# A change to a kernel

A Trainium2 kernel in raw Bass. Each change is traced through the code before it is run; then its result is given, and at the end why.

## The inputs

From the reference program:

~~~python
D_MODEL = 1024
BATCH = 1
SEQ = 1024
DEPTH = 1
CHUNK = 64
BLOCK = 128
N_META = 16
FRONT = BLOCK
META_START = FRONT - N_META
N_MIXERS = 3
SB_DIM = 128
SB_HEADS = D_MODEL // SB_DIM
DIFF_DIM = 128
DIFF_HEADS = D_MODEL // (2 * DIFF_DIM)
SWA_DIM = 64
SWA_Q_HEADS = D_MODEL // SWA_DIM
SWA_KV_HEADS = SWA_Q_HEADS // 8
SWA_GROUP = SWA_Q_HEADS // SWA_KV_HEADS
WINDOW = 128
WINDOW_CHUNKS = WINDOW // CHUNK
D_FF = 2816
ROPE_THETA = 10000.0
RMS_EPS = 1e-5
NEG = -1e30
HI = lax.Precision.HIGHEST
kernel_name = "hybrid_stickbreak_diff_swa_macaron"
_drawn_inputs = setup_inputs
def setup_inputs(seed: int = 0) -> dict:
    key = jax.random.key(seed)
    ks = jax.random.split(key, 19)
    n_sb = len(range(0, DEPTH, N_MIXERS))
    n_diff = len(range(1, DEPTH, N_MIXERS))
    n_swa = len(range(2, DEPTH, N_MIXERS))
    def normal(k, shape, scale):
        return scale * jax.random.normal(k, shape, jnp.float32)
    def gain(k, shape):
        return 1.0 + 0.02 * jax.random.normal(k, shape, jnp.float32)
    swa_cols = (SWA_Q_HEADS + 2 * SWA_KV_HEADS) * SWA_DIM
    return {
        "x": normal(ks[0], (BATCH, SEQ, D_MODEL), 1.0),
        "meta_tokens": normal(ks[1], (N_META, D_MODEL), 1.0),
        "ffn1_norm": gain(ks[2], (DEPTH, D_MODEL)),
        "ffn1_w_in": normal(ks[3], (DEPTH, D_MODEL, 2 * D_FF), D_MODEL ** -0.5),
        "ffn1_w_out": normal(ks[4], (DEPTH, D_FF, D_MODEL), D_FF ** -0.5),
        "mix_norm": gain(ks[5], (DEPTH, D_MODEL)),
        "ffn2_norm": gain(ks[6], (DEPTH, D_MODEL)),
        "ffn2_w_in": normal(ks[7], (DEPTH, D_MODEL, 2 * D_FF), D_MODEL ** -0.5),
        "ffn2_w_out": normal(ks[8], (DEPTH, D_FF, D_MODEL), D_FF ** -0.5),
        "sb_w_qkv": normal(ks[9], (n_sb, D_MODEL, 3 * SB_HEADS * SB_DIM), D_MODEL ** -0.5),
        "sb_w_o": normal(ks[10], (n_sb, SB_HEADS * SB_DIM, D_MODEL), D_MODEL ** -0.5),
        "diff_w_qkv": normal(ks[11], (n_diff, D_MODEL, 3 * DIFF_HEADS * 2 * DIFF_DIM), D_MODEL ** -0.5),
        "diff_lambda": normal(ks[12], (n_diff, 4, DIFF_DIM), 0.1),
        "diff_subln": gain(ks[13], (n_diff, 2 * DIFF_DIM)),
        "diff_w_o": normal(ks[14], (n_diff, DIFF_HEADS * 2 * DIFF_DIM, D_MODEL), D_MODEL ** -0.5),
        "swa_w_qkv": normal(ks[15], (n_swa, D_MODEL, swa_cols), D_MODEL ** -0.5),
        "swa_sinks": normal(ks[16], (n_swa, SWA_Q_HEADS), 0.5),
        "swa_w_o": normal(ks[17], (n_swa, SWA_Q_HEADS * SWA_DIM, D_MODEL), D_MODEL ** -0.5),
        "final_norm": gain(ks[18], (D_MODEL,)),
    }
def setup_inputs(seed=0):
    import zlib
    import numpy as np
    out = dict(_drawn_inputs(seed))
    spreads = {}
    factors = {'meta_tokens': 3.045,
     'ffn1_norm': 6.193,
     'mix_norm': 4.176,
     'ffn2_norm': 8.0,
     'final_norm': 2.901}
    for name, (base, spread) in spreads.items():
        noise = np.random.default_rng([zlib.crc32(name.encode()), seed]).standard_normal(out[name].shape)
        drawn = base * np.exp(spread * noise) if base else spread * noise
        out[name] = __import__('jax').numpy.asarray(drawn.astype(out[name].dtype))
    for name, factor in factors.items():
        out[name] = (out[name] * factor).astype(out[name].dtype)
    return out
~~~

## The kernel

This version passes the check below. Parts that the changes do not touch are left out, as marked.

~~~python
from contextlib import ExitStack
import concourse.bass as bass
from concourse import mybir
F32 = mybir.dt.float32
F32R = mybir.dt.float32r
ALU = mybir.AluOpType
ACT = mybir.ActivationFunctionType
P = 128
BANK = 512
FRAMES, META, D_MODEL = 1024, 16, 1024
TOKENS = FRAMES + META
KT = D_MODEL // P
D_FF = 2816
FF_PAIRS = D_FF // (2 * P)
FF_TILES = D_FF // P
HK = KT // 2
HEADS = 8
EPS = 1e-5
Q_SCALE = float(P) ** -0.5
NEG = -1e30
ALL_CHUNKS = [(c * 260, 260) for c in range(4)]
FRAME_CHUNKS = [(0, BANK), (BANK, BANK)]
FFN1, QKV, FFN2 = range(3)
HALF = (TOKENS // 2, TOKENS // 2, FRAMES // 2)
UNIT_CHUNKS = (2, 2, 1)
BLOCKS = (FF_TILES, 3 * HEADS // 2, FF_TILES)
UNITS = tuple(blocks - 1 for blocks in BLOCKS)
PRODUCTS = 7
TARGETS = "abcdadc"
SLOT_OF = (0, 1, 2, 3, 4, 5, 3)
UNIT_BANKS = ({"a": 0, "b": 6, "c": 2, "d": 4}, {"a": 4, "b": 0, "c": 6, "d": 2}, {"a": 1, "b": 2, "c": 3, "d": 5})
NORM_BANKS = ((6, 4), (0, 2), (2, 4))
# ... lines 33 to 43 stand in the diff
SLOT_FREE = {2: 5, 1: 6, 5: 7, 3: 8}
FIRST_WEIGHTS = (0, 4, 2, 1, 5, 3)
def hi_count(v, k):
    return SPLIT.index(v) * HK + k + 1
def over(u, v):
    return PRODUCTS * u + (MADE.index(v) if isinstance(u, int) and u == 0 else v) + 1
META_TILE = FRAMES // P
X_TILES = [range(0, 5), range(5, META_TILE + 1)]
TILES = META_TILE + 1
PAIR_ORDER = (3, 2, 1, 0)
BLOCK_STEPS = {6: [(6, 9)], 7: [(7, 9)], 4: [(4, 6), (6, 9)], 5: [(5, 9)],
               2: [(2, 5), (5, 9)], 3: [(3, 5), (5, 9)], 0: [(0, 3), (3, 6), (6, 9)], 1: [(1, 5), (5, 9)]}
STEPS = [(b, t0, t1) for pair in PAIR_ORDER for b in (2 * pair, 2 * pair + 1) for t0, t1 in BLOCK_STEPS[b]]
S = len(STEPS)
PAIRS = len(PAIR_ORDER)
ROW_AT, ROW_TILES = (0, 9 * P, 17 * P), (9, 8, 4)
ROW_OF = {6: 2, 7: 0, 4: 1, 5: 2, 2: 0, 3: 1, 0: 0, 1: 1}
BETA_AT = (7736, 2688, 3088)
# ... lines 62 to 74 left out
    return STEPS[s][2] == TILES
def pair_of(s):
    return PAIR_ORDER.index(STEPS[s][0] // 2)
def odd(s):
    return STEPS[s][0] % 2
def before(s):
    return s - 3 if s >= 3 else (-2, -1, -3)[s]
def row_before(s):
    row = ROW_OF[STEPS[s][0]]
    same = [t for t in range(S) if ROW_OF[STEPS[t][0]] == row and STEPS[t][0] != STEPS[s][0]]
    earlier = [t for t in same if t < s]
    return earlier[-1] if earlier else max(same) - S
MIX_SLOTS = [max(s for s in range(S) if pair_of(s) == place) + W_LAG for place in range(PAIRS)]
VT_HI_SLOTS = [s + 1 for s in VT_SLOTS]
V_PARTS = len(VT_ROUNDS) + 1
VT_NEEDED = (2, 3, 3, 4)
def score_at(s):
    return P if step_cols(s)[1] < 2 * P else 0
O_ORDER = [(1, dt) for dt in range(KT)] + [(0, dt) for dt in (4, 5, 0, 1, 2, 3, 6, 7)]
O_BANKS = (6, 7, 0, 1)
RING_FREE, INPUT_FREE, LATE_INPUT_FREE = 10, 12, 14
def wait(engine, semaphore, value):
    if isinstance(value, int) and value <= 0:
        return
    engine.wait_ge(semaphore, value)
def build(nc, x, meta, gains_in, w1_in, w1_out, w2_in, w2_out, w_qkv, w_o, g_final, out):
    ctx = ExitStack()
    with ctx:
        def sbuf(name, shape, dtype):
            return ctx.enter_context(nc.sbuf_tensor(name, shape, dtype))
        def sem(name):
            return ctx.enter_context(nc.semaphore(name))
        h = sbuf("h", [P, KT, TOKENS], F32)
        def plain(name, at, cols):
# ... lines 109 to 115 stand in the diff
        mask = sbuf("mask", [P, 3 * P], F32R)
        ident = sbuf("ident", [P, P], F32)
        ones = sbuf("ones", [P, P], F32)
        gains = sbuf("gains", [P, 3, KT], F32)
        stats = sbuf("stats", [P, KT, 4], F32)
        eps = sbuf("eps", [P, 1], F32)
        zero = sbuf("zero", [P, 1], F32)
        psum = ctx.enter_context(nc.psum_tensor("psum", [P, 8, BANK], F32))
        hidden_dram = nc.dram_tensor("hidden", (FF_TILES * P, TOKENS), F32).ap()
        qkv_dram = nc.dram_tensor("qkv", (3 * HEADS * P, META + TOKENS), F32).ap()[:, META:]
        def piece(arena, at, *dims):
            size = 1
            for n in dims:
                size *= n
            flat = arena[:, at:at + size]
            if len(dims) == 2:
                return flat.rearrange("p (a b) -> p a b", a=dims[0])
            if len(dims) == 3:
                return flat.rearrange("p (a b c) -> p a b c", a=dims[0], b=dims[1])
            if len(dims) == 4:
                return flat.rearrange("p (a b c d) -> p a b c d", a=dims[0], b=dims[1], c=dims[2])
            return flat
        def banks(n, at):
            if UNIT_CHUNKS[n] == 1:
                return psum[:, at, 0:HALF[n]]
            return psum[:, at:at + 2, 0:HALF[n] // 2]
        def flat(n, ap):
            return ap if UNIT_CHUNKS[n] == 1 else ap.rearrange("p (c w) -> p c w", c=UNIT_CHUNKS[n])
# ... lines 144 to 152 stand in the diff
            return banks(n, UNIT_BANKS[n][name])
        sq_half = [piece(scratch, 4112, 2, HALF[n]) for n in range(3)]
        raw_gu = piece(scratch, 0, 2, KT, P)
        a11, a12 = raw_gu[:, 0, 0:HK], raw_gu[:, 0, HK:KT]
        a21, a22 = raw_gu[:, 1, 0:HK], raw_gu[:, 1, HK:KT]
        s3 = piece(scratch, 2048, HK, P)
        s2 = piece(scratch, 2560, HK, P)
        xy, c22, g0, g1, u0 = (scratch[:, 3072 + 520 * j:3072 + 520 * (j + 1)] for j in range(5))
        raw_d = piece(scratch, 0, 2, D_MODEL)
        raw_h = piece(scratch, 5672, 2, TOKENS)
        rows = [scratch[:, at:at + tiles * P] for at, tiles in zip(ROW_AT, ROW_TILES)]
        beta = [scratch[:, at:at + cols] for at, cols in zip(BETA_AT, (BANK, 400, 400))]
        raw_v = piece(scratch, 3592, TOKENS)
        raw_k = piece(scratch, 5672, TOKENS)
        raw_q = piece(scratch, 6712, FRAMES)
        raw_wo = [piece(scratch, at, HEADS, P) for at in (5672, 6712)]
        out_tiles = piece(scratch, 0, 4, D_MODEL)
        gain_row = piece(scratch, 4096, D_MODEL)
        square_out = piece(scratch, 6144, 2, BANK)
        ring = piece(arena, 0, 6, 2, HK, P)
        def region(j):
            at = 6 * 1024 + (PRODUCTS - 1 - j) * 4160
            return arena[:, at:at + 4160]
        def inputs(n, j):
            return region(REGION_OF[n][j])[:, 0:2 * HK * HALF[n]].rearrange("p (a k t) -> p a k t", a=2, k=HK)
# ... lines 178 to 189 left out
        def row_part(s, at, n):
            row = ROW_OF[STEPS[s][0]]
            at -= (TILES - ROW_TILES[row]) * P
            return rows[row][:, at:at + n]
# ... lines 194 to 199 left out
        norms = [{name: sem(f"norm{n}_{name}") for name in
                  ("squared", "summed", "root", "rstd", "un", "hi", "lo", "lo_pool")} for n in range(3)]
        ffns = [{name: sem(f"ffn{n}_{name}") for name in
                 ("p_loaded", "p_hi", "p_lo", "p_used", "p_gate", "p_up", "w_loaded", "mixed", "w_hi", "w_lo", "used", "x_copied", "y", "w", "c22", "c21", "c12",
# ... lines 204 to 220 left out
        o_grouped, o_added = sem("o_grouped"), sem("o_added")
# ... lines 222 to 232 left out
        def lo_made(engine, n, v, k):
            if v in LO_BY_DVE[n]:
                engine.wait_ge(norms[n]["lo"], HK * LO_BY_DVE[n].index(v) + k + 1)
            else:
                engine.wait_ge(norms[n]["lo_pool"], HK * LO_BY_POOL[n].index(v) + k + 1)
        block = ctx.enter_context(nc.Block())
        @block.sync
        def _(sp_eng):
            def load_x(t):
                rows = META if t == META_TILE else P
                src = meta[:, :] if t == META_TILE else x[t * P:(t + 1) * P, :]
                sp_eng.dma_start(x_tiles[0:rows, t, :], src).then_inc(x_loaded[t], 16)
# ... lines 245 to 255 left out
            def load_weights(n, u):
# ... lines 257 to 260 left out
                sp_eng.wait_ge(s["w_lo"], PRODUCTS * u - 2)
                sp_eng.dma_start(raw_gu[:, 1], up).then_inc(s["w_loaded"], 16)
            def store_plain(n):
                s, half = ffns[n], HALF[n]
                if n == QKV:
                    parts_of = (("p_gate", 1, 0, half, g0), ("p_up", 1, BLOCKS[QKV], half, u0),
                                ("p_gate", 2, 0, 0, c22), ("p_up", 2, BLOCKS[QKV], 0, g1))
                else:
                    parts_of = (("p_up", 1, 0, 0, u0), ("p_up", 2, 0, half, c22))
                for done, count, tile, begin, src in parts_of:
                    rows = (qkv_dram if n == QKV else hidden_dram)[tile * P:(tile + 1) * P, begin:begin + half]
                    sp_eng.wait_ge(s[done], count)
                    sp_eng.dma_start(rows, src[:, 0:half]).then_inc(s["stored"], 16)
            def store_hidden(n, u):
                s, half = ffns[n], HALF[n]
                rows = hidden_dram[bass.ds((u + 1) * P, P), :]
                sp_eng.wait_ge(s["hid0"], u + 1)
                sp_eng.dma_start(rows[:, 0:half], u0[:, 0:half]).then_inc(s["stored"], 16)
                sp_eng.wait_ge(s["hid1"], u + 1)
                sp_eng.dma_start(rows[:, half:2 * half], c22[:, 0:half]).then_inc(s["stored"], 16)
            def store_qkv(u):
                s, half = ffns[QKV], HALF[QKV]
                for done, tile, begin, src in (("silu0", 0, half, g0), ("c22", BLOCKS[QKV], 0, g1),
                                               ("c21", BLOCKS[QKV], half, u0), ("c12", 0, 0, c22)):
                    rows = qkv_dram[bass.ds((u + 1 + tile) * P, P), begin:begin + half]
                    sp_eng.wait_ge(s[done], u + 1)
                    sp_eng.dma_start(rows, src[:, 0:half]).then_inc(s["stored"], 16)
# ... lines 288 to 291 left out
            def load_hidden(n, i):
                s = ffns[n]
                rows = hidden_dram[bass.ds(i * (2 * P), 2 * P), 0:2 * HALF[n]].rearrange("(t p) d -> p t d", p=P)
                sp_eng.dma_start(raw_h[:, :, 0:2 * HALF[n]], rows).then_inc(s["h_loaded"], 16)
            def ffn(n):
# ... lines 297 to 302 left out
                sp_eng.wait_ge(s["w_lo"], PRODUCTS * (UNITS[n] - 1) + 5)
# ... lines 304 to 321 left out
            def load_k(hd):
                rows_of = qkv_dram[bass.ds((hd + HEADS) * P, P), :]
                frames, metas = rows_of[:, META:], rows_of[:, 0:META]
                wait(sp_eng, k_lo, 2 * hd)
                sp_eng.dma_start(raw_k[:, 0:FRAMES], frames).then_inc(k_loaded, 16)
                sp_eng.dma_start(raw_k[:, FRAMES:], metas).then_inc(k_loaded, 16)
            def load_q(hd):
                frames = qkv_dram[bass.ds(hd * P, P), META:]
                wait(sp_eng, q_lo, 2 * hd)
                sp_eng.dma_start(raw_q, frames).then_inc(q_loaded, 16)
            def load_v(hd):
                rows_of = qkv_dram[bass.ds((hd + 2 * HEADS) * P, P), :]
                frames, metas = rows_of[:, META:], rows_of[:, 0:META]
                wait(sp_eng, v_transposed, len(VT_ROUNDS) * hd)
# ... lines 336 to 363 left out
            load_plain(FFN2)
            ffn(FFN2)
# ... lines 366 to 373 left out
        def _(pool):
# ... lines 375 to 379 left out
                                    pattern=[[-1, P]], channel_multiplier=1).then_inc(const_set, 1)
            nc.gpsimd.affine_select(out=mask[:], in_=h[:, 0, 0:3 * P], compare_op=ALU.is_gt, fill=NEG, base=-P,
                                    pattern=[[1, 3 * P]], channel_multiplier=-1).then_inc(const_set, 1)
            pool.wait_ge(const_set, 4)
            nc.gpsimd.tensor_copy(ident_r[:], ident[:]).then_inc(const_set, 1)
            def weight_lo(n, v, count):
                slot, source = ring[:, SLOT_OF[v]], (a11, s2, a21, s3, a12, a22, s2)[v]
                pool.wait_ge(ffns[n]["w_hi"], count)
                nc.gpsimd.tensor_tensor(slot[:, 1], source, slot[:, 0].bitcast(F32), ALU.subtract)\
                    .then_inc(ffns[n]["w_lo"], 1)
            def plain_weights(n):
                for i, (half, up) in enumerate(PLAIN_SLOT):
                    slot = ring[:, PLAIN_SLOT[half, up]]
                    pool.wait_ge(ffns[n]["p_hi"], i + 1)
                    nc.gpsimd.tensor_tensor(slot[:, 1], (a11, a12, a21, a22)[2 * half + up],
                                            slot[:, 0].bitcast(F32), ALU.subtract).then_inc(ffns[n]["p_lo"], 1)
            def rows_lo(n, v):
                for k in range(HK):
                    ins = inputs(n, v)
                    pool.wait_ge(norms[n]["hi"], hi_count(v, k))
                    if (n, v, k) == (FFN2, 4, HK - 1):
                        pool.wait_ge(o_grouped, LATE_INPUT_FREE + 1)
                    nc.gpsimd.tensor_tensor(flat(n, ins[:, 1, k]), part(n, PART_OF[v], k),
                                            flat(n, ins[:, 0, k].bitcast(F32)), ALU.subtract)\
                        .then_inc(norms[n]["lo_pool"], 1)
            def units(n):
                s = ffns[n]
                def mix(out, in0, in1, op):
                    nc.gpsimd.tensor_tensor(out, in0, in1, op).then_inc(s["mixed"], 1)
                plain_weights(n)
                if n == FFN1:
                    rows_lo(n, 0)
                pool.wait_ge(s["w_loaded"], 32)
                mix(s3, a11, a21, ALU.subtract)
                pool.wait_ge(s["mixed"], 1)
                mix(a21, a21, a22, ALU.add)
                pool.wait_ge(s["mixed"], 2)
                mix(s2, a21, a11, ALU.subtract)
                weight_lo(n, 0, 1)
                weight_lo(n, 4, 2)
                if n != FFN1:
# ... lines 421 to 427 stand in the diff
                mix(s2, a12, s2, ALU.subtract)
                weight_lo(n, 5, 5)
                weight_lo(n, 3, 6)
                for at, v in enumerate((0, 6, 1, 2, 4, 5)):
                    weight_lo(n, v, 7 + at)
                with pool.Fori(1, UNITS[n] - 1) as u:
                    for at, v in enumerate((3, 0, 6, 1, 2, 4, 5)):
                        weight_lo(n, v, PRODUCTS * u + 6 + at)
            def last_weight_lo(n, v, count):
                slot = ring[:, SLOT_OF[v]]
                pool.wait_ge(ffns[n]["w_hi"], PRODUCTS * (UNITS[n] - 1) + count)
                nc.gpsimd.tensor_tensor(slot[:, 1], {3: s3, 6: s2}[v], slot[:, 0].bitcast(F32), ALU.subtract)\
                    .then_inc(ffns[n]["w_lo"], 1)
            def down(n):
                s, half = ffns[n], HALF[n]
                def down_lo(i, j):
                    pool.wait_ge(s["d_hi"], i + 1)
# ... lines 445 to 485 left out
            pool.wait_ge(ffns[QKV]["w_lo"], PRODUCTS * UNITS[QKV])
            nc.gpsimd.memset(scratch[:, 0:21 * P], 0.0).then_inc(const_set, 1)
# ... lines 488 to 491 left out
                for j in (1, 0):
                    head(2 * i + 2 - j, j)
            head(HEADS - 1, 1, last=True)
            for dt in range(2, KT):
                split_wo(dt)
            units(FFN2)
            down(FFN2)
        @block.scalar
        def _(act):
            def take_high(c):
                for t in X_TILES[c]:
                    cols = META if t == META_TILE else P
                    act.wait_ge(x_transposed, t + 1)
                    src = psum[:, 2 * (t % 2) + 1, :].rearrange("p (k c) -> p k c", k=4)[:, :, 0:cols]
                    nc.scalar.activation(h[:, 4:8, t * P:t * P + cols], src, ACT.Copy).then_inc(h_high, 1)
                act.wait_ge(h_high, X_TILES[c][-1] + 1)
                act.wait_ge(h_low, X_TILES[c][-1] + 1)
            def split_rows(n, v):
                for k in range(HK):
# ... lines 511 to 518 stand in the diff
                        .then_inc(norms[n]["hi"], 1)
            def norm_halves(n, tile_ready, orders=(range(KT), range(KT))):
                s, half = norms[n], HALF[n]
                def square(c, kt, m):
                    wait(act, s["summed"], m - 1)
                    nc.scalar.activation(sq_half[n][:, m % 2], h[:, kt, c * half:(c + 1) * half], ACT.Square)\
                        .then_inc(s["squared"], 1)
                def root(c):
                    act.wait_ge(s["summed"], KT * (c + 1))
                    sums = banks(n, NORM_BANKS[n][c])
                    nc.scalar.activation(sums, sums, ACT.Sqrt, scale=1.0 / D_MODEL, bias=eps[:, 0:1])\
                        .then_inc(s["root"], 1)
                nc.scalar.preload_act_table(ACT.Sqrt)
                if n == QKV:
                    plain_weights(n)
                    early_weights(n)
                for c in range(2):
                    for at, kt in enumerate(orders[c]):
                        if n == FFN2 and KT * c + at == RING_FREE + 1:
                            plain_weights(n)
                        if (n, c, at) in ((QKV, 1, KT - 2), (FFN2, 1, HK)):
                            split_rows(n, 0)
                        if (n, c, at) == (FFN2, 1, KT - 2):
                            early_weights(n)
                            split_rows(n, 4)
                        tile_ready(c, kt)
                        square(c, kt, KT * c + at)
                    if n == FFN1 and c == 0:
                        plain_weights(n)
                    if n == FFN1 and c == 1:
                        split_rows(n, 0)
                    root(c)
                if n != FFN2:
                    split_rows(n, 4)
                if n == FFN1:
                    early_weights(n)
            def weight_hi(n, v):
                source = (a11, s2, a21, s3, a12, a22, s2)[v]
                nc.scalar.activation(ring[:, SLOT_OF[v], 0], source, ACT.Copy).then_inc(ffns[n]["w_hi"], 1)
            def early_weights(n):
                act.wait_ge(ffns[n]["w_loaded"], 32)
                weight_hi(n, 0)
                weight_hi(n, 4)
            def plain_weights(n):
                s = ffns[n]
                if n == FFN2:
                    act.wait_ge(o_grouped, RING_FREE)
                act.wait_ge(s["p_loaded"], 32)
                for half, up in PLAIN_SLOT:
                    nc.scalar.activation(ring[:, PLAIN_SLOT[half, up], 0], (a11, a12, a21, a22)[2 * half + up], ACT.Copy)\
                        .then_inc(s["p_hi"], 1)
            def units(n):
                s, half = ffns[n], HALF[n]
                ffn, last_unit = n != QKV, UNITS[n] - 1
                def product_over(u, v):
# ... lines 574 to 583 stand in the diff
                    if ffn:
                        nc.scalar.activation(flat(n, g0[:, 0:half]), target(n, "a"), ACT.Silu).then_inc(s["silu0"], 1)
                    else:
                        act.wait_ge(s["stored"], 64 * u + 64)
                        nc.scalar.activation(flat(n, g0[:, 0:half])[:, ::-1, ::-1], target(n, "a"), ACT.Copy)\
                            .then_inc(s["silu0"], 1)
                def silu_second(u):
                    act.wait_ge(s["c12"], u + 1)
# ... lines 592 to 599 stand in the diff
                    else:
                        nc.scalar.activation(out[:, ::-1, ::-1], bank, ACT.Copy).then_inc(s["p_gate"], 1)
                def first_weight(v):
                    if SLOT_OF[v] in SLOT_FREE:
                        act.wait_ge(s["p_used"], SLOT_FREE[SLOT_OF[v]])
                    weight_hi(n, v)
                def first_unit():
                    split_rows(n, 7)
                    plain_gate(0)
                    split_rows(n, 6)
                    split_rows(n, 2)
# ... lines 611 to 622 stand in the diff
                    weight_hi(n, 0)
                    act.wait_ge(s["mixed"], 4)
                    product_over(0, 3)
                    weight_hi(n, 6)
                    act.wait_ge(s["mixed"], 7)
                    for v in (1, 2, 4, 5):
                        product_over(0, v)
                        weight_hi(n, v)
                    if ffn:
                        silu_second(0)
                def unit(u, last):
                    act.wait_ge(s["used"], PRODUCTS * u)
                    weight_hi(n, 3)
                    copy_x(u)
                    if not last:
                        act.wait_ge(s["w_loaded"], 32 * u + 64)
                        weight_hi(n, 0)
                    elif ffn:
# ... lines 641 to 662 left out
            def hidden_hi(n, i, j):
                s, half = ffns[n], HALF[n]
# ... lines 665 to 667 left out
            def down(n):
                s = ffns[n]
                downs = KT * (len(ALL_CHUNKS) if n == FFN1 else len(FRAME_CHUNKS))
                act.wait_ge(s["used"], PRODUCTS * (UNITS[n] - 1) + 4)
# ... lines 672 to 696 left out
            def split_wo(dt):
                if dt < 4:
                    act.wait_ge(scored, S * (HEADS - 1 if dt < 2 else HEADS))
                elif dt == 4:
# ... lines 701 to 705 left out
            def transposed_hi(t, hd):
# ... lines 707 to 709 left out
                wait(act, mixed, PAIRS * hd + place - 1)
# ... lines 711 to 713 left out
            def mix_hi(place, hd):
                pair = PAIR_ORDER[place]
                act.wait_ge(mixed, PAIRS * hd + place + 1)
                nc.scalar.activation(o[:, 0, hd, pair * 2 * P:(pair + 1) * 2 * P] if isinstance(hd, int) else
                                     o[:, 0, bass.ds(hd, 1), pair * 2 * P:(pair + 1) * 2 * P],
                                     psum[:, MIX_BANKS[place % 2], 0:2 * P] if isinstance(hd, int) else
# ... lines 720 to 750 left out
            def take_v(r, hd):
# ... lines 752 to 754 left out
                wait(act, mixed, PAIRS * hd)
# ... lines 756 to 761 left out
            act.wait_ge(ffns[QKV]["used"], PRODUCTS * UNITS[QKV])
# ... lines 763 to 776 left out
            norm_halves(FFN2, h_ready_2, ([dt for _, dt in O_ORDER[:KT]], [dt for _, dt in O_ORDER[KT:]]))
            units(FFN2)
            down(FFN2)
            ffn_over(act, FFN2)
            for t in range(FRAMES // P):
                for half in range(2):
                    m = 2 * t + half
                    act.wait_ge(out_transposed, m + 1)
                    wait(act, out_squared, m - 1)
# ... lines 786 to 791 left out
        def _(dve):
# ... lines 793 to 799 left out
            def reciprocal(n, c):
                s, sums = norms[n], banks(n, NORM_BANKS[n][c])
                dve.wait_ge(s["root"], c + 1)
                nc.vector.reciprocal(sums, sums).then_inc(s["rstd"], 1)
            def rows(n, name):
                (kt, c), half = ROWS[name], HALF[n]
                dve.wait_ge(norms[n]["rstd"], c + 1)
                for k in range(HK):
                    nc.vector.scalar_tensor_tensor(out=part(n, name, k),
                                                   in0=flat(n, h[:, kt + k, c * half:(c + 1) * half]),
                                                   scalar=gains[:, n, kt + k:kt + k + 1],
                                                   in1=banks(n, NORM_BANKS[n][c]),
                                                   op0=ALU.mult, op1=ALU.mult).then_inc(norms[n]["un"], 1)
            def combine(n, name, in0, in1, over_split=None):
                for k in range(HK):
                    dve.wait_ge(norms[n]["un"], STEPS_TO[name] - HK + k + 1)
                    if over_split is not None:
                        lo_made(dve, n, over_split, k)
                    nc.vector.tensor_tensor(part(n, name, k), part(n, in0, k), part(n, in1, k), ALU.subtract)\
# ... lines 819 to 824 stand in the diff
                                            flat(n, ins[:, 0, k].bitcast(F32)), ALU.subtract)\
                        .then_inc(norms[n]["lo"], 1)
            def combinations(n):
                def plain_up(c):
                    f, half = ffns[n], HALF[n]
                    dve.wait_ge(f["p_used"], 4 + 4 * c)
                    if n == QKV:
                        out, bank = flat(n, (u0, g1)[c][:, 0:half]), target(n, "cd"[c])
                        nc.vector.tensor_copy(out[:, ::-1, ::-1], bank).then_inc(f["p_up"], 1)
                    else:
                        dve.wait_ge(f["p_gate"], c + 1)
                        nc.vector.tensor_tensor(flat(n, (u0, c22)[c][:, 0:half]), flat(n, (g0, g1)[c][:, 0:half]),
                                                target(n, "cd"[c]), ALU.mult).then_inc(f["p_up"], 1)
                rows(n, "B12")
                rows(n, "B22")
# ... lines 840 to 850 stand in the diff
            def add_share(n, chunks, i, c, dt):
                (at, cols), m = chunks[c], c * KT + dt
                dve.wait_ge(ffns[n]["down"], KT * len(chunks) * i + m + 1)
                nc.vector.scalar_tensor_tensor(out=h[:, dt, at:at + cols], in0=psum[:, 4 + m % 4, 0:cols],
                                               scalar=0.5, in1=h[:, dt, at:at + cols],
                                               op0=ALU.mult, op1=ALU.add).then_inc(ffns[n]["added"], 1)
            def units(n):
                s, half = ffns[n], HALF[n]
                ffn, last_unit = n != QKV, UNITS[n] - 1
                def add(out, in0, bank, done, reverse=False):
                    dst = flat(n, out[:, 0:half])
                    if reverse:
                        dst = dst[:, ::-1, ::-1]
                    nc.vector.tensor_tensor(dst, flat(n, in0[:, 0:half]), target(n, bank), ALU.add).then_inc(s[done], 1)
                def mix(out, in0, in1, op):
                    nc.vector.tensor_tensor(out, in0, in1, op).then_inc(s["mixed"], 1)
                def product_over(u, v):
                    dve.wait_ge(s["used"], over(u, v))
                def unit(u, last):
                    product_over(u, 1)
                    dve.wait_ge(s["x_copied"], u + 1)
                    add(xy, xy, "b", "y")
# ... lines 873 to 875 left out
                    add(c22, xy, "d", "w")
                    dve.wait_ge(s["w"], u + 1)
                    if ffn:
                        add(c22, c22, "c", "c22")
                    else:
                        add(g1, c22, "c", "c22", reverse=True)
                    if not last:
                        dve.wait_ge(s["w_loaded"], 32 * u + 64)
                        dve.wait_ge(s["w_lo"], PRODUCTS * u + 6)
# ... lines 885 to 888 left out
                        dve.wait_ge(s["w_lo"], PRODUCTS * u + 8)
                        mix(s2, a21, a11, ALU.subtract)
                    product_over(u, 5)
                    if ffn:
                        add(u0, xy, "d", "c21")
                        dve.wait_ge(s["silu0"], u + 1)
                        dve.wait_ge(s["c21"], u + 1)
                        nc.vector.tensor_tensor(u0[:, 0:half], g0[:, 0:half], u0[:, 0:half], ALU.mult).then_inc(s["hid0"], 1)
                    else:
                        add(u0, xy, "d", "c21", reverse=True)
                    if not last:
                        dve.wait_ge(s["w_lo"], PRODUCTS * u + 11)
                        mix(s2, a12, s2, ALU.subtract)
                    product_over(u, 6)
                    if ffn:
                        add(g1, xy, "c", "c12")
                        dve.wait_ge(s["silu1"], u + 1)
                        nc.vector.tensor_tensor(c22[:, 0:half], g1[:, 0:half], c22[:, 0:half], ALU.mult)\
                            .then_inc(s["hid1"], 1)
                    else:
                        dve.wait_ge(s["c22"], u + 1)
                        add(c22, xy, "c", "c12", reverse=True)
# ... lines 911 to 914 left out
            def down(n, chunks):
# ... lines 916 to 919 left out
                for c in range(len(chunks)):
                    if n == FFN1 and c == 3:
                        reciprocal(QKV, 0)
                    for dt in range(KT):
                        add_share(n, chunks, FF_PAIRS - 1, c, dt)
                        if n == FFN1 and c == 3 and dt == HK:
                            rows(QKV, "B11")
# ... lines 927 to 945 left out
            def mix_lo(place, hd):
# ... lines 947 to 949 left out
                if isinstance(hd, int):
# ... lines 951 to 985 left out
            def add_output(n):
                chunk, dt = O_ORDER[n]
                cols = slice((1 - chunk) * BANK, (2 - chunk) * BANK)
                dve.wait_ge(o_grouped, n + 1)
# ... lines 990 to 994 left out
            rows(FFN1, "B11")
            rows(FFN1, "B21")
            reciprocal(FFN1, 1)
            rows_lo(FFN1, 4)
# ... lines 999 to 1001 left out
            rows(QKV, "B21")
            reciprocal(QKV, 1)
            combinations(QKV)
            units(QKV)
            dve.wait_ge(ffns[QKV]["used"], PRODUCTS * UNITS[QKV])
            nc.vector.memset(v[:, :, META_TILE, :].bitcast(F32), 0.0).then_inc(zero_set, 1)
            for j in range(2):
                nc.vector.memset(w_t[j][:, :, 0, P:].bitcast(F32), 0.0).then_inc(zero_set, 1)
            dve.wait_ge(const_set, CONSTANTS + 1)
            dve.wait_ge(zero_set, 5)
            head(0, first=True)
            with dve.Fori(1, HEADS) as hd:
                head(hd)
            for s in range(W_LAG + 1):
                tail(s, HEADS - 1)
            for n in range(KT):
                add_output(n)
            for n in range(KT, 2 * KT):
                if n == KT + 3:
                    reciprocal(FFN2, 0)
                if n == KT + 4:
                    rows(FFN2, "B11")
                if n == KT + 5:
                    rows(FFN2, "B21")
                add_output(n)
            reciprocal(FFN2, 1)
            combinations(FFN2)
            units(FFN2)
            down(FFN2, FRAME_CHUNKS)
            dve.wait_ge(gains_loaded, 32)
            def scale_rows(t):
                if t >= 4:
                    dve.wait_ge(out_stored[t % 4], 16 * (t // 4))
                dve.wait_ge(out_rstd, t + 1)
                for half in range(2):
                    cols = slice(half * BANK, (half + 1) * BANK)
                    nc.vector.scalar_tensor_tensor(out=out_tiles[:, t % 4, cols], in0=psum[:, (2 * t + half) % 8, :],
                                                   scalar=stats[:, t, 3:4], in1=gain_row[:, cols],
                                                   op0=ALU.mult, op1=ALU.mult).then_inc(out_scaled, 1)
            for t in range(FRAMES // P):
                dve.wait_ge(out_squared, 2 * t + 2)
                nc.vector.tensor_tensor(stats[:, t, 2:3], stats[:, t, 0:1], stats[:, t, 1:2], ALU.add)\
                    .then_inc(out_total, 1)
                if t:
                    scale_rows(t - 1)
                dve.wait_ge(out_root, t + 1)
# ... lines 1048 to 1050 left out
        def _(pe):
# ... lines 1052 to 1056 left out
            def transpose_x(c):
                for t in X_TILES[c]:
                    rows = META if t == META_TILE else P
# ... lines 1060 to 1063 left out
                    for kt in range(KT):
                        dst = psum[:, 2 * (t % 2) + kt // 4, (kt % 4) * P:(kt % 4) * P + rows]
                        last = nc.tensor.transpose(dst, x_tiles[0:rows, t, kt * P:(kt + 1) * P],
                                                   ident[0:rows, 0:rows])
                    last.then_inc(x_transposed, 1)
            def sums(n, c, ats=range(KT)):
                s, bank = norms[n], NORM_BANKS[n][c]
                for at in ats:
                    m = c * KT + at
                    pe.wait_ge(s["squared"], m + 1)
                    half, parts_of = HALF[n], UNIT_CHUNKS[n]
# ... lines 1075 to 1080 left out
            def units(n):
                s = ffns[n]
                cols = HALF[n] // UNIT_CHUNKS[n]
                def multiply(v, kts):
                    slot, ins = ring[:, SLOT_OF[v]], inputs(n, v)
                    for c in range(UNIT_CHUNKS[n]):
                        dst = psum[:, UNIT_BANKS[n][TARGETS[v]] + c, 0:cols]
                        at = slice(c * cols, (c + 1) * cols)
                        for kt in kts:
                            last = product(dst, (slot[:, 0, kt], slot[:, 1, kt]), (ins[:, 0, kt, at], ins[:, 1, kt, at]),
                                           start=v < 4 and kt == 0, stop=(v in (1, 4, 5, 6)) and kt == HK - 1)
                    if kts[-1] == HK - 1:
                        last.then_inc(s["used"], 1)
                def plain_unit():
                    if n == QKV:
                        ffn_over(pe, FFN1)
                    elif n == FFN2:
                        pe.wait_ge(o_added, 2 * KT)
                    for i, ((half, up), v, name) in enumerate(PLAIN):
# ... lines 1100 to 1102 left out
                        elif i == 4:
                            pe.wait_ge(norms[n]["un"], STEPS_TO["B22"] + HK)
                        for k in range(HK):
                            lo_made(pe, n, v, k)
                            for c in range(UNIT_CHUNKS[n]):
                                at = slice(c * cols, (c + 1) * cols)
                                last = product(psum[:, UNIT_BANKS[n][name] + c, 0:cols],
                                               (weights_of[:, 0, k], weights_of[:, 1, k]),
                                               (ins[:, 0, k, at], ins[:, 1, k, at]),
                                               start=up == 0 and k == 0, stop=up == 1 and k == HK - 1)
                        last.then_inc(s["p_used"], 1)
                def first_unit():
                    for v in MADE:
                        pe.wait_ge(s["w_lo"], {0: 1, 4: 2, 2: 3, 1: 4, 5: 5, 3: 6, 6: 8}[v])
                        if v in (0, 1):
                            pe.wait_ge(s["p_gate"], v + 1)
                        elif v in (2, 3):
                            pe.wait_ge(s["p_up"], v - 1)
                        elif v == 4:
                            pe.wait_ge(s["x_copied"], 1)
                        elif v == 5:
                            pe.wait_ge(s["w"], 1)
                        else:
                            pe.wait_ge(s["c22"], 1)
                        for k in range(HK):
                            lo_made(pe, n, v, k)
                            multiply(v, [k])
                def unit(u):
                    pe.wait_ge(s["w_lo"], PRODUCTS * u)
                    pe.wait_ge(s["silu0"], u)
                    multiply(0, range(HK))
                    pe.wait_ge(s["w_lo"], PRODUCTS * u + 2)
                    pe.wait_ge(s["y"], u)
                    multiply(1, range(HK))
                    pe.wait_ge(s["w_lo"], PRODUCTS * u + 3)
                    wait(pe, s["c12"], u)
                    multiply(2, range(HK))
                    pe.wait_ge(s["w_lo"], PRODUCTS * u + 6)
                    wait(pe, s["c21"], u)
                    multiply(3, range(HK))
                    pe.wait_ge(s["x_copied"], u + 1)
                    multiply(4, range(HK))
                    pe.wait_ge(s["w"], u + 1)
                    multiply(5, range(HK))
                    if isinstance(u, int) and u == UNITS[n] - 1:
                        pe.wait_ge(s["w_lo"], PRODUCTS * UNITS[n])
                    else:
                        pe.wait_ge(s["w_lo"], PRODUCTS * u + 8)
                    pe.wait_ge(s["c22"], u + 1)
                    multiply(6, range(HK))
# ... lines 1153 to 1157 left out
            def down_phase(n, chunks):
                s, adds = ffns[n], KT * len(chunks)
                def down(i, j, c, norm=None):
# ... lines 1161 to 1164 left out
                    for dt in range(KT):
                        m = c * KT + dt
                        if m >= 4 or not (isinstance(i, int) and i == 0):
# ... lines 1168 to 1259 left out
            def output_group(n):
# ... lines 1261 to 1268 left out
                last.then_inc(o_grouped, 1)
# ... lines 1270 to 1277 left out
            pe.wait_ge(ffns[QKV]["c12"], UNITS[QKV])
# ... lines 1279 to 1286 left out
            for n in range(2 * KT):
                output_group(n)
                if n >= 2:
                    sums(FFN2, (n - 2) // KT, [(n - 2) % KT])
            sums(FFN2, 1, [KT - 2, KT - 1])
            units(FFN2)
            down_phase(FFN2, FRAME_CHUNKS)
            ffn_over(pe, FFN2)
# ... lines 1295 to 1322 left out
~~~

## The check

Each version is built for the chip and then run in the instruction-level simulator with its race detector on. The run must end, and the outputs must be finite and agree with the reference within bounds. A version can fail by a data race, a semaphore race, a deadlock, NaN or inf, wrong values, a read of memory that it has not written, or a refusal by the build. The simulator fills memory that was never written with NaN and refuses most reads of bytes that still belong to an earlier tile. The race detector takes semaphore waits and drains, with what follows from them, as order. Queue order serves between TensorE's matmuls and transposes, except in the row-tile case below; on another engine it does not order a compute instruction's write after an earlier compute instruction's read, whatever the distance. It also counts as data races, when nothing orders them, two engines on one PSUM bank and 32-partition quadrant, reads included; two matmuls from different row tiles of one tiling mode into one bank and quadrant; and two Pool instructions in which different Q7 cores both read or both write the same 16 partitions, the cores being counted from each operand's start partition. A wait on an engine's compute instruction covers its earlier compute instructions. Most reads of SBUF or PSUM bytes last written under another tensor's name are refused, padding included.

## Change 1, to the kernel above

~~~diff
--- before.py
+++ after.py
@@ -33,11 +33,11 @@
 PART_OF = ("B11", "T2", "T1", "T3", "B21", "T4", "B22", "B12")
 MADE = (0, 4, 2, 3, 1, 5, 6)
 SPLIT = (0, 4, 7, 6, 2, 3, 1, 5)
-REGION_OF = ((0, 1, 2, 3, 4, 5, 6, 1), (4, 6, 0, 2, 5, 1, 3, 6), (0, 1, 3, 4, 2, 5, 6, 1))
+REGION_OF = ((0, 1, 2, 3, 4, 5, 6, 3), (4, 6, 0, 2, 5, 1, 3, 2), (0, 1, 3, 4, 2, 5, 6, 4))
 STEPS_TO = {"B11": 0, "B21": 4, "B12": 8, "B22": 12, "T1": 16, "T3": 20, "T2": 24, "T4": 28}
 ROWS = {"B11": (0, 0), "B21": (HK, 0), "B12": (0, 1), "B22": (HK, 1)}
-LO_BY_DVE = ((4, 6, 3, 1, 5), (6, 3, 1, 5), (6, 3, 1, 5))
-LO_BY_POOL = ((0, 7, 2), (0, 4, 7, 2), (0, 4, 7, 2))
+LO_BY_DVE = ((4, 6, 2, 3, 1, 5), (6, 2, 3, 1, 5), (6, 2, 3, 1, 5))
+LO_BY_POOL = ((0, 7), (0, 4, 7), (0, 4, 7))
 PLAIN = (((0, 0), 0, "a"), ((1, 0), 0, "c"), ((0, 1), 4, "a"), ((1, 1), 4, "c"),
          ((0, 0), 7, "b"), ((1, 0), 7, "d"), ((0, 1), 6, "b"), ((1, 1), 6, "d"))
 PLAIN_SLOT = {(0, 0): 2, (0, 1): 5, (1, 0): 1, (1, 1): 3}
@@ -109,7 +109,7 @@
             with nc.sbuf_tensor(name + "_at", [P, at], F32), nc.sbuf_tensor(name, [P, cols], F32) as there:
                 return there
         plain_x = plain("plain_x", 6 * 1024, (META_TILE + 1) * D_MODEL)
-        plain_regions = {j: plain(f"plain{j}", 6 * 1024 + (PRODUCTS - 1 - j) * 4160, 4160) for j in range(1, 6)}
+        plain_regions = {j: plain(f"plain{j}", 6 * 1024 + (PRODUCTS - 1 - j) * 4160, 4160) for j in (1, 5, 6)}
         arena = sbuf("arena", [P, 35392], F32R)
         scratch = sbuf("scratch", [P, 8320], F32)
         ident_r = sbuf("ident_r", [P, P], F32R)
@@ -144,9 +144,7 @@
         def part(n, name, k):
             if name in ("B11", "T1"):
                 return flat(n, scratch[:, 5672 + k * HALF[n]:5672 + (k + 1) * HALF[n]])
-            if name == "B21":
-                return flat(n, (xy, c22, u0, scratch[:, 7752:])[k][:, 0:HALF[n]])
-            v, low = {"B12": (3, 1), "T3": (3, 1), "B22": (5, 0), "T2": (5, 0), "T4": (5, 1)}[name]
+            v, low = {"B21": (1, 0), "B12": (1, 1), "T3": (1, 1), "B22": (5, 0), "T2": (5, 0), "T4": (5, 1)}[name]
             at = (low * HK + k) * HALF[n]
             return flat(n, plain_regions[REGION_OF[n][v]][:, at:at + HALF[n]])
         def target(n, name):
@@ -421,7 +419,6 @@
                     rows_lo(n, 0)
                     rows_lo(n, 4)
                 rows_lo(n, 7)
-                rows_lo(n, 2)
                 weight_lo(n, 2, 3)
                 weight_lo(n, 1, 4)
                 pool.wait_ge(s["w_lo"], 4)
@@ -511,8 +508,10 @@
                     act.wait_ge(norms[n]["un"], STEPS_TO[PART_OF[v]] + k + 1)
                     if n == FFN2 and v in (0, 4):
                         act.wait_ge(o_grouped, INPUT_FREE if v == 0 else LATE_INPUT_FREE)
+                    elif v == 3:
+                        act.wait_ge(ffns[n]["p_used"], 6)
                     elif v == 1:
-                        act.wait_ge(ffns[n]["p_used"], 6)
+                        act.wait_ge(norms[n]["un"], STEPS_TO["T4"] + k + 1)
                     elif v == 5:
                         lo_made(act, n, 1, k)
                     nc.scalar.activation(flat(n, inputs(n, v)[:, 0, k]), part(n, PART_OF[v], k), ACT.Copy)\
@@ -574,10 +573,7 @@
                     act.wait_ge(s["used"], over(u, v))
                 def copy_x(u):
                     product_over(u, 0)
-                    if isinstance(u, int) and u == 0:
-                        act.wait_ge(s["p_up"], 2)
-                    else:
-                        act.wait_ge(s["c12"], u)
+                    wait(act, s["c12"], u)
                     nc.scalar.activation(flat(n, xy[:, 0:half]), target(n, "a"), ACT.Copy).then_inc(s["x_copied"], 1)
                 def first_out(u):
                     product_over(u, 4)
@@ -592,8 +588,6 @@
                     nc.scalar.activation(g1[:, 0:half], g1[:, 0:half], ACT.Silu).then_inc(s["silu1"], 1)
                 def plain_gate(c):
                     act.wait_ge(s["p_used"], 3 + 4 * c)
-                    if n == QKV and c == 1:
-                        act.wait_ge(norms[n]["un"], STEPS_TO["T4"] + HK)
                     out, bank = flat(n, (g0, (g1 if ffn else c22))[c][:, 0:half]), target(n, "ab"[c])
                     if ffn:
                         nc.scalar.activation(out, bank, ACT.Silu).then_inc(s["p_gate"], 1)
@@ -611,12 +605,12 @@
                     act.wait_ge(s["mixed"], 3)
                     first_weight(2)
                     first_weight(1)
-                    split_rows(n, 3)
                     plain_gate(1)
                     first_weight(5)
                     first_weight(3)
+                    copy_x(0)
+                    split_rows(n, 3)
                     split_rows(n, 1)
-                    copy_x(0)
                     split_rows(n, 5)
                     first_out(0)
                     act.wait_ge(s["w_loaded"], 64)
@@ -819,6 +813,8 @@
                         .then_inc(norms[n]["un"], 1)
             def rows_lo(n, v):
                 for k in range(HK):
+                    if v == 1:
+                        lo_made(dve, n, 3, k)
                     ins = inputs(n, v)
                     dve.wait_ge(norms[n]["hi"], hi_count(v, k))
                     nc.vector.tensor_tensor(flat(n, ins[:, 1, k]), part(n, PART_OF[v], k),
@@ -840,11 +836,12 @@
                 rows_lo(n, 6)
                 combine(n, "T1", "B12", "B11", over_split=0)
                 combine(n, "T3", "B22", "B12", over_split=7)
+                plain_up(0)
+                rows_lo(n, 2)
+                dve.wait_ge(ffns[n]["w_lo"], 4)
+                rows_lo(n, 3)
                 combine(n, "T2", "B22", "T1", over_split=6)
                 combine(n, "T4", "B21", "T2")
-                dve.wait_ge(norms[n]["un"], STEPS_TO["T4"] + HK)
-                plain_up(0)
-                rows_lo(n, 3)
                 plain_up(1)
                 rows_lo(n, 1)
                 rows_lo(n, 5)
~~~

### Trace

1. The diff, in order.
 - `REGION_OF`: input set 7 moves from region 1/6/1 to 3/2/4 (FFN1/QKV/FFN2), sharing with set 3.
 - `LO_BY_DVE`, `LO_BY_POOL`: the low half of set 2 goes from Pool to DVE.
 - `plain_regions`: keys become 1, 5, 6.
 - `part`: B21 leaves scratch (`xy, c22, u0, 7752:`) for the low-0 half of set 1's region. B12/T3 go to its low-1 half.
 - Pool `units`: `rows_lo(n, 2)` removed.
 - `split_rows`: the `p_used` 6 wait moves to v 3, and v 1 waits for T4 on `un`.
 - `copy_x(0)`: loses its `p_up` 2 wait. `plain_gate(1)` loses a QKV `un` wait.
 - `first_unit`: `copy_x(0)` now precedes splits 3, 1, 5.
 - DVE `rows_lo`: v 1 waits for lo 3. `combinations` reordered, with a `w_lo` 4 wait.

2. Are the keys complete? Sets 1 and 5 map to regions (1,5), (6,1), (1,5). All lie in {1, 5, 6}, so every lookup resolves. The range 6144 + (6-j)*4160 stays within 35392 columns.

3. Do the counts match? DVE issues lows 4 (FFN1 only), 6, 2, 3, 1, 5, exactly `LO_BY_DVE`. Pool issues 0, 4 (not FFN1), 7. ACT's order 0, 4, 7, 6, 2, 3, 1, 5 still equals `SPLIT`, so `hi_count` holds.

4. Could hi 1 destroy a B21 still being read? ACT writes `inputs(n, 1)[:, 0, k]` over B21 k. The `T4 + k + 1` wait covers DVE's reads. Pool reads B21 in `rows_lo(n, 4)` for QKV and FFN2. `plain_gate(1)` runs earlier on ACT and waits `p_used` 7, and PE's third product already needed lo 4. Ordered.

5. Could lo 1 destroy T3? `lo_made(dve, n, 3, k)` is added. Lo 3 itself waited on hi 3, so both T3 readers are done. T3 over B12: `over_split=7` covers Pool's read, and the `un` wait of 16+k+1 covers the T1 read. T2 over B22 waits for T3 k and for lo 6. Closed.

6. Set 3 over set 7: products 5 and 6 read set 7, and hi 3 waits `p_used` 6. Lo 3 follows hi 3.

7. Does the new order deadlock? DVE waits `w_lo` 4, so Pool needs `w_hi` 4, so ACT needs `first_weight(1)` and `p_used` 6. Those products need sets 0, 4 and 7, whose lows come from Pool or from earlier DVE work. `copy_x(0)` needs `used` 1; PE's v 0 needs `p_gate` 1 and `w_lo` 1. PE's v 2 needs `p_up` 1, and `plain_up(0)` precedes `rows_lo(n, 2)`. Hi 3 needs T3, computed before `rows_lo(n, 3)`. The printed waits give no cycle.

8. `copy_x(0)` lost `p_up` 2. `xy` no longer holds B21, so the T4 read that this wait covered is gone. The same reason covers the QKV wait on `c22`. No printed reader remains.

9. When is B21 first written in each norm?
 - FFN1: region 1 is columns 26944-31104. `plain_x` ends at 6144+9216=15360, so there is no overlap.
 - QKV: region 6. `rows(QKV, "B21")` follows FFN1's down phase, whose last `add_share` waits for the final down count. PE reads are finished.
 - FFN2: `if n == KT + 5: rows(FFN2, "B21")` stands before `add_output(13)`, in the output projection. DVE has then waited only for `o_grouped` 13. Is region 1 free?

10. The arena layout in that phase is among the left-out lines, but the printed constants bound it. `o` has hi/lo, 8 heads and 1024 frames: 16384 columns. Eight `w_o` column groups of 2*8*128=2048 make another 16384. Raw copies have only two scratch slots, and all eight groups are used again in the second half of `O_ORDER`, so the split copies must be resident.

11. Where can they lie?
 - Weights for FFN2 enter the ring (0-6144) after `RING_FREE` 10, while `o` is read to group 16, so `o` is not in the ring slots being filled.
 - Region 0 is written after 12 groups and region 2 after 14, so neither holds `o`. That leaves 6144-22784, 16640 columns, as the only gap that fits 16384.
 - Of the weight groups, dt 4 and 5 are finished at 10 and can sit in the ring. The other six, dt 0, 1, 2, 3, 6, 7, need 12288 columns of roughly the 12600-12860 above `o`.

12. Region 0 at 12 matches dt 0, 1 finished. Region 2 at 14 matches dt 2, 3. Pool's low write with k=3 waits for one more: `pool.wait_ge(o_grouped, LATE_INPUT_FREE + 1)`. That write is region 2 plus 7*512, columns 26368-26880, while k=2 just below it needs only 14. Group index 14 is dt 6. Its block thus starts at 26368 or later and, at 2048 columns (1024 even for one half), runs well past 26944 into region 1. Dt 7 must lie nearby. Region 1 therefore holds `w_o` data for groups 14 and 15.

13. Followed through: DVE's B21 k=0 write covers 26944-27456. Its waits are `rstd` 1, from `reciprocal(FFN2, 0)` at n=11, and `o_grouped` 13. PE's group 14 reads those columns as weights and signals only `o_grouped` 15. DVE's `add_output(13)` comes after the write and waits only for 14 anyway. No printed wait orders the write after the read. In the old code B21 was in scratch at that moment, and region 1 was first written by hi 7, after B12 and so after all 16 groups. The move drops that protection; the guards `INPUT_FREE` and `LATE_INPUT_FREE` serve only v 0 and 4.

14. Could ACT's or PE's progress order it indirectly? `sums` for the later FFN2 half lag the groups by two. `rstd` 1 needs only the first eight squares, with PE at about group index 9. That does not reach group 15.

15. Weighing: counts, lifetimes inside `combinations` and the wait graph hold. The finding is the early FFN2 B21 write into region 1 beside the last output-projection matmuls. It is an unordered write against PE reads. If the write lands first, PE would read bytes written under `plain1`, or wrong weights, but the unordered pair is what is expected to be reported first. The layout is inferred from the printed guards, which leaves some doubt. The forecast is a data race.

Verdict before the run: it fails with a data race (chance of passing: 14 in 100).

### Result

The version failed with a data race.

~~~text
RaceCondition: Single-core race (core 0)
READ(arena) without proper synchronization with prior op WRITE(plain1) which is DVE instruction #1112, but this READ is only synchronized with DVE instructions through #1105.
Prior Instruction I-3697 : DVE TensorScalarPtr out=[dt.float32@plain1_set+512:[[4160, 128], [1, 512]]] in=[dt.float32@h_set+5200:[[8320, 128], [1, 512]], dt.float32@gains_set+21:[[24, 128], [1, 1]], dt.float32@psum_set+1024:[[4096, 128], [1, 512]]] op0=AluOpType.mult reverse0=False op1=AluOpType.mult reverse1=False apply_transpose=False is_tensor_scalar_addr=False is_scalar_tensor_tensor=True is_tensor_tensor_scan=False negate_second_output=False  update:S[norm2_un]++1
Current Instruction I-8659 :  PE Matmult out=[dt.float32@psum_set:[[4096, 128], [1, 512]]] in=[dt.float32r@arena_set+6144:[[35392, 128], [1, 512]], dt.float32r@arena_set+27680:[[35392, 128], [1, 128]]] start_tensor_calc=False stop_tensor_calc=False tile_size=(128, 128) tile_position=(0, 0) 
~~~

## Trying a fix

Steps 12 and 13 found it: DVE #1112 writes `plain1`+512, columns 27456 to 27967, which is B21's k = 1 for FFN2; PE I-8659 reads weights at `arena`+27680. The write must follow all 16 output groups, so it moves behind the last `add_output`, which waits for `o_grouped` 16.

~~~diff
--- before.py
+++ after.py
@@ -1019,7 +1019,6 @@
                 if n == KT + 4:
                     rows(FFN2, "B11")
-                if n == KT + 5:
-                    rows(FFN2, "B21")
                 add_output(n)
+            rows(FFN2, "B21")
             reciprocal(FFN2, 1)
             combinations(FFN2)
~~~

B21 now follows `o_grouped` 16, with the `un` order unchanged. ACT stops at set 4 before squares 14 and 15, but PE needs only squares 12 and 13, already made, up to and just after group 15, so no cycle appears. `reciprocal(FFN2, 1)` still comes after B21. Bank 2 keeps its scale. The left-out lines and a fault that this race hid in the new FFN2 order remain the risk. Chance of passing: 83 in 100.

The patched version passed the check.

The run confirms that the patch cures the race (it was not run on a chip). "The write must follow all 16 output groups" is unproven: the message shows one group's read, and the arena layout is left out. B21 no longer overlaps groups 14 and 15, and ACT's squares 14 and 15 wait behind it. With B21 after `o_grouped` 16, both set 4 waits on `LATE_INPUT_FREE` look redundant.

## Why change 1 failed

The rule is the checker's: a write by one engine and a read of the same columns by another need a semaphore path between them. Before the change, B21's place in scratch kept this early write off the weights. The Trainium skill's page "Trainium Architecture — The Big Picture" calls unsynced concurrent access to the same memory a real hazard, so a chip could multiply by norm rows instead of weights (not run).

The trace in hindsight. The forecast was right, and by the right cause; steps 9, 12 and 13 decided it, and they hold. Step 13 follows k = 0, while the message names k = 1; both come from the same call. Step 14 stands too: the first eight squares are summed once PE reaches n = 9, which leaves group 14 open.

Steps 10 to 12 inferred the arena layout from the guards. The reported read confirms weights inside region 1. That dt 7 lies nearby remains a guess. Step 9's claim that FFN1's reads are finished also rested partly on left-out lines; the patched version's pass agrees with it.

To carry over. When an intermediate moves from scratch into a shared arena region, check its earliest write in every phase, not only its later readers: here the phase that overlaps the previous stage's matmuls needed a wait for the last weight read of the columns that it writes. Guards on neighbouring regions can reveal who still occupies the columns when the layout is not printed.
